# A change to a kernel

A Trainium2 kernel in raw Bass. Each change is traced through the code before it is run; then its result is given, and at the end why.

## The inputs

From the reference program:

~~~python
D_MODEL = 1024
BATCH = 1
SEQ = 2048
DEPTH = 1
SB_HEADS = 8
SB_HEAD_DIM = 64
SB_WIDTH = SB_HEADS * SB_HEAD_DIM
MLA_HEADS = 8
MLA_NOPE_DIM = 64
MLA_ROPE_DIM = 32
MLA_QK_DIM = MLA_NOPE_DIM + MLA_ROPE_DIM
MLA_V_DIM = 64
MLA_WIDTH = MLA_HEADS * MLA_V_DIM
Q_LORA_RANK = 384
KV_LORA_RANK = 256
ROPE_THETA = 10000.0
MIX_WIDTH = SB_WIDTH + MLA_WIDTH
Q_BLOCK = 128
EPS = 1e-6
IN_SIZES = (SB_WIDTH, SB_WIDTH, SB_WIDTH, SB_WIDTH,
            Q_LORA_RANK, KV_LORA_RANK, MLA_ROPE_DIM, MLA_WIDTH)
IN_COLS = sum(IN_SIZES)
kernel_name = "hymba_stickbreaking_mla_adaln"
_drawn_inputs = setup_inputs
def setup_inputs(seed: int = 0) -> dict:
    key = jax.random.key(seed)
    ks = jax.random.split(key, 16)
    D = D_MODEL
    def nrm(k, shape, std):
        return jax.random.normal(k, shape, jnp.float32) * std
    def gain(k, n):
        return 1.0 + 0.01 * jax.random.normal(k, (DEPTH, n), jnp.float32)
    return {
        "x": nrm(ks[0], (BATCH, SEQ, D), 1.0),
        "c": nrm(ks[1], (BATCH, D), 1.0),
        "positions": jnp.broadcast_to(jnp.arange(SEQ, dtype=jnp.int32), (BATCH, SEQ)),
        "w_ada": nrm(ks[2], (DEPTH, D, 3 * D), 0.5 * D ** -0.5),
        "b_ada": nrm(ks[3], (DEPTH, 3 * D), 0.01),
        "norm_w": gain(ks[4], D),
        "w_in": nrm(ks[5], (DEPTH, D, IN_COLS), D ** -0.5),
        "q_lora_norm": gain(ks[6], Q_LORA_RANK),
        "w_uq": nrm(ks[7], (DEPTH, Q_LORA_RANK, MLA_HEADS * MLA_QK_DIM), Q_LORA_RANK ** -0.5),
        "kv_lora_norm": gain(ks[8], KV_LORA_RANK),
        "w_ukv": nrm(ks[9], (DEPTH, KV_LORA_RANK, MLA_HEADS * (MLA_NOPE_DIM + MLA_V_DIM)),
                     KV_LORA_RANK ** -0.5),
        "q_head_norm": gain(ks[10], MLA_QK_DIM),
        "k_head_norm": gain(ks[11], MLA_QK_DIM),
        "w_out": nrm(ks[12], (DEPTH, MIX_WIDTH, D), MIX_WIDTH ** -0.5),
    }
def setup_inputs(seed=0):
    import zlib
    import numpy as np
    out = dict(_drawn_inputs(seed))
    spreads = {}
    factors = {'b_ada': 8.0,
     'norm_w': 8.0,
     'q_lora_norm': 8.0,
     'w_uq': 5.012,
     'kv_lora_norm': 8.0,
     'q_head_norm': 8.0,
     'k_head_norm': 8.0}
    for name, (base, spread) in spreads.items():
        noise = np.random.default_rng([zlib.crc32(name.encode()), seed]).standard_normal(out[name].shape)
        drawn = base * np.exp(spread * noise) if base else spread * noise
        out[name] = __import__('jax').numpy.asarray(drawn.astype(out[name].dtype))
    for name, factor in factors.items():
        out[name] = (out[name] * factor).astype(out[name].dtype)
    return out
~~~

## The kernel

This version passes the check below. Parts that the changes do not touch are left out, as marked.

~~~python
from contextlib import ExitStack
import numpy as np
import concourse.bass as bass
from concourse import mybir
F32 = mybir.dt.float32
F32R = mybir.dt.float32r
I32 = mybir.dt.int32
ALU = mybir.AluOpType
ACT = mybir.ActivationFunctionType
AX = mybir.AxisListType
P = 128
S = 2048
D = 1024
KD = D // P
NB = S // P
H = 8
HD = 64
NOPE, ROPE = 64, 32
QK = NOPE + ROPE
HALF = ROPE // 2
QR, KVR = 384, 256
LAT = QR + KVR
LATC = LAT + ROPE
KQ, KKV = QR // P, KVR // P
EPS = 1e-6
SB_SCALE = HD ** -0.5
MLA_SCALE = QK ** -0.5
MASKED = -1e30
QG = 4
GROUPS = NB // QG
GW = QG * P
TWO_PI = 2 * np.pi
TP1 = 6.28125
TP2 = float(np.float32(TWO_PI - TP1))
TP3 = float(np.float32(TWO_PI - TP1 - TP2))
ROUNDER = 12582912.0
PI_BELOW = 3.1415925
class Stage:
    def __init__(self, nc, ctx, stage):
        self.nc, self.ctx, self.stage, self.sems = nc, ctx, stage, []
        ctx.callback(self.end)
    def end(self):
        self.nc.clear_and_free_semaphores(self.sems)
        self.nc.all_engine_barrier()
    def sb(self, name, shape, dt=F32):
        return self.ctx.enter_context(self.nc.sbuf_tensor(f"{self.stage}_{name}", shape, dt))
    def ps(self, name, shape, dt=F32):
        return self.ctx.enter_context(self.nc.psum_tensor(f"{self.stage}_{name}", shape, dt))
    def sem(self, name):
        self.sems.append(self.nc.alloc_semaphore(f"{self.stage}_{name}"))
        return self.sems[-1]
def reached(eng, sem, count):
    if not isinstance(count, int) or count > 0:
        eng.wait_ge(sem, count)
def make_identity(nc, eng, ident, sem):
    nc.gpsimd.memset(ident[:], 0.0).then_inc(sem, 1)
    eng.wait_ge(sem, 1)
    nc.gpsimd.affine_select(out=ident[:], in_=ident[:], compare_op=ALU.not_equal, fill=1.0, base=0,
# ... lines 59 to 134 stand in the diff
            make_identity(nc, pool, ident, s_ident)
# ... lines 136 to 247 stand in the diff
    with ExitStack() as ctx:
        m = Stage(nc, ctx, "pt")
        s_step = m.sem("step")
        w = [m.sb(f"w{i}", [P, KD, P]) for i in range(2)]
        wh = [m.sb(f"wh{i}", [P, KD, P], F32R) for i in range(2)]
        wl = [m.sb(f"wl{i}", [P, KD, P], F32R) for i in range(2)]
        oh = [m.sb(f"oh{i}", [P, 512], F32R) for i in range(SLOTS)]
        ol = [m.sb(f"ol{i}", [P, 512], F32R) for i in range(SLOTS)]
        sg = [m.sb(f"sg{i}", [P, 512]) for i in range(SLOTS)]
        og = [m.sb(f"og{i}", [P, 512]) for i in range(SLOTS)]
        po = [m.ps(f"po{i}", [P, 512]) for i in range(8)]
        s_w = [m.sem(f"w{i}") for i in range(2)]
        s_wh = m.sem("wh")
        s_wl = m.sem("wl")
        s_mm = m.sem("mm")
        s_one = m.sem("one")
        s_two = m.sem("two")
        s_st = [m.sem(f"st{i}") for i in range(SLOTS)]
        s_gst = [m.sem(f"gst{i}") for i in range(SLOTS)]
        block = ctx.enter_context(nc.Block())
        @block.sync
        def _(sp):
            for b in range(2):
                sp.dma_start(w[b][:], t["w_feat"][b].rearrange("p (k n) -> p k n", k=KD)).then_inc(s_w[b], 16)
            def stores(n, b, gate, blk):
                for q in range(4):
                    sp.wait_ge(s_two, 4 * n + q + 1)
                    sp.sem_inc(s_step, 1)
                    cols = slice(q * 512, (q + 1) * 512)
                    if gate:
                        sp.dma_start(gates[blk, :, cols], og[q][:]).then_inc(s_gst[q], 16)
                    else:
                        sp.dma_start(qkT[0, blk, :, cols], oh[q][:].bitcast(F32)).then_inc(s_st[q], 16)
                        sp.dma_start(qkT[1, blk, :, cols], ol[q][:].bitcast(F32)).then_inc(s_st[q], 16)
            def step(n, b, gate, blk, more):
                if more:
                    sp.wait_ge(s_wl, n + 1)
                    sp.sem_inc(s_step, 1)
                    sp.dma_start(w[b][:], t["w_feat"][n + 2].rearrange("p (k n) -> p k n", k=KD)).then_inc(s_w[b], 16)
                stores(n, b, gate, blk)
            with sp.Fori(0, 4) as i:
                for b in range(2):
                    step(2 * i + b, b, False, 2 * i + b, True)
            with sp.Fori(0, 3) as i:
                for b in range(2):
                    step(8 + 2 * i + b, b, True, 2 * i + b, True)
            for b in range(2):
                step(14 + b, b, True, 6 + b, False)
            for q in range(4):
                sp.wait_ge(s_st[q], 32 * 8 + 16)
                sp.wait_ge(s_gst[q], 16 * 8 + 16)
        @block.scalar
        def _(act):
            def weights(n, b, hb):
                act.wait_ge(s_w[b], 16 * (hb + 1))
                act.wait_ge(s_mm, 4 * n + 4)
                nc.scalar.activation(wh[b][:], w[b][:], ACT.Copy).then_inc(s_wh, 1)
            def first(n, b, gate):
                for q in range(4):
                    act.wait_ge(s_mm, 4 * n + q + 9)
                    if gate:
                        act.wait_ge(s_two, 4 * n + q - 3)
                        nc.scalar.activation(sg[q][:], po[4 * b + q][:], ACT.Sigmoid).then_inc(s_one, 1)
                    else:
                        act.wait_ge(s_st[q], 32 * n + 16)
                        nc.scalar.activation(oh[q][:], po[4 * b + q][:], ACT.Copy).then_inc(s_one, 1)
            for q in range(4):
                act.sem_inc(s_st[q], 16)
            weights(0, 0, 0)
            weights(1, 1, 0)
            with act.Fori(0, 4) as i:
# ... lines 319 to 321 left out
            with act.Fori(0, 3) as i:
# ... lines 323 to 328 left out
        def _(dve):
            def weights(n, b):
                dve.wait_ge(s_wh, n + 1)
                nc.vector.tensor_tensor(wl[b][:], w[b][:], wh[b][:].bitcast(F32), ALU.subtract).then_inc(s_wl, 1)
            def second(n, b, gate):
                for q in range(4):
                    dve.wait_ge(s_one, 4 * n + q + 1)
                    if gate:
                        dve.wait_ge(s_gst[q], 16 * (n - 7))
                        nc.vector.tensor_tensor(og[q][:], po[4 * b + q][:], sg[q][:], ALU.mult).then_inc(s_two, 1)
                    else:
                        nc.vector.tensor_tensor(ol[q][:], po[4 * b + q][:], oh[q][:].bitcast(F32),
                                                ALU.subtract).then_inc(s_two, 1)
            for q in range(4):
                dve.sem_inc(s_gst[q], 16)
            weights(0, 0)
            weights(1, 1)
            with dve.Fori(0, 4) as i:
# ... lines 347 to 349 left out
            with dve.Fori(0, 3) as i:
# ... lines 351 to 356 left out
        def _(pe):
            def products(n, b, wait_banks):
                pe.wait_ge(s_wl, n + 1)
                for q in range(4):
                    if wait_banks:
                        pe.wait_ge(s_two, 4 * n + q - 7)
                    cols = slice(q * 512, (q + 1) * 512)
                    for k in range(KD):
                        nc.tensor.matmul(po[4 * b + q][:], wh[b][:, k, :], hh[:, k, cols], start=(k == 0), stop=False)
                        nc.tensor.matmul(po[4 * b + q][:], wh[b][:, k, :], hl[:, k, cols], start=False, stop=False)
                        mm = nc.tensor.matmul(po[4 * b + q][:], wl[b][:, k, :], hh[:, k, cols], start=False,
                                              stop=(k == KD - 1))
                    mm.then_inc(s_mm, 1)
            pe.sem_inc(s_mm, 8)
            products(0, 0, False)
            products(1, 1, False)
            with pe.Fori(1, NBLK // 2) as i:
                for b in range(2):
                    products(2 * i + b, b, True)
def project_n(nc, t, hT, vS, latS):
    WN = H * HD + LATC
    CH = LATC // 2
    with ExitStack() as ctx:
        m = Stage(nc, ctx, "pn")
        s_step = m.sem("step")
# ... lines 382 to 388 left out
        junk = m.sb("junk", [P, QR])
        gain = m.sb("gain", [P, LAT])
        eps = m.sb("eps", [P, 2])
        power = m.sb("power", [P, 2])
        ssq = [m.sb(f"ssq{i}", [P, 2]) for i in range(2)]
        m2 = [m.sb(f"m2{i}", [P, 2]) for i in range(2)]
        rstd = [m.sb(f"rstd{i}", [P, 2]) for i in range(2)]
        pv = [m.ps(f"pv{i}", [P, 512]) for i in range(2)]
        pl = [[m.ps(f"pl{i}{j}", [P, 512]) for j in range(2)] for i in range(2)]
        s_w = [m.sem(f"w{i}") for i in range(KD)]
        s_wh = m.sem("wh")
        s_wl = m.sem("wl")
        s_gain = m.sem("gain")
        s_const = m.sem("const")
# ... lines 403 to 408 left out
        s_ssq = m.sem("ssq")
        s_m = m.sem("m")
        s_rstd = m.sem("rstd")
# ... lines 412 to 416 left out
        def _(sp):
            for k in range(KD):
                sp.dma_start(w[k][:], t["w_tok"][k * P:(k + 1) * P, :]).then_inc(s_w[k], 16)
            for b in range(2):
                sp.dma_start(hs[b][:].bitcast(F32), hT[b].rearrange("p (l k n) -> p l k n", l=2, k=KD)).then_inc(s_hs[b], 16)
            sp.dma_start(gain[:, 0:QR], t["q_lora_norm"].partition_broadcast(P)).then_inc(s_gain, 16)
            sp.dma_start(gain[:, QR:LAT], t["kv_lora_norm"].partition_broadcast(P)).then_inc(s_gain, 16)
            def step(i, b, more):
                n = 2 * i + b
                if more:
                    sp.wait_ge(s_l, n + 1)
                    sp.sem_inc(s_step, 1)
                    sp.dma_start(hs[b][:].bitcast(F32), hT[n + 2].rearrange("p (l k n) -> p l k n", l=2, k=KD)).then_inc(s_hs[b], 16)
                sp.wait_ge(s_vl, n + 1)
                sp.sem_inc(s_step, 1)
                sp.dma_start(vS[n], vt[b][:].rearrange("p h l d -> p (h l d)").bitcast(F32)).then_inc(s_vst[b], 16)
                sp.wait_ge(s_ln, 2 * n + 6)
                sp.sem_inc(s_step, 1)
                sp.dma_start(latS[n], ln[b][:]).then_inc(s_lst[b], 16)
            with sp.Fori(0, NB // 2 - 1) as i:
# ... lines 437 to 444 left out
        def _(pool):
            nc.gpsimd.memset(power[:], -0.5).then_inc(s_const, 1)
            nc.gpsimd.memset(eps[:], EPS).then_inc(s_const, 1)
            pool.wait_ge(s_const, 2)
            with pool.Fori(0, NB // 2) as i:
                for b in range(2):
                    n = 2 * i + b
                    pool.wait_ge(s_ssq, 2 * n + 3)
                    nc.gpsimd.tensor_tensor(m2[b][:], ssq[b][:], eps[:], ALU.add).then_inc(s_m, 1)
                    pool.wait_ge(s_m, n + 1)
                    nc.gpsimd.tensor_tensor(rstd[b][:], m2[b][:], power[:], ALU.pow).then_inc(s_rstd, 1)
        @block.scalar
        def _(act):
            for k in range(KD):
                act.wait_ge(s_w[k], 16)
                nc.scalar.activation(wh[:, k, :], w[k][:], ACT.Copy).then_inc(s_wh, 1)
            act.sem_inc(s_ln, 4)
            act.sem_inc(s_ssq, 1)
            for b in range(2):
                act.sem_inc(s_vst[b], 16)
                act.sem_inc(s_lst[b], 16)
            with act.Fori(0, NB // 2) as i:
                for b in range(2):
# ... lines 468 to 470 left out
                    nc.scalar.activation(vt[b][:, :, 0, :], pv[b][:].rearrange("p (h d) -> p h d", h=H),
                                         ACT.Copy).then_inc(s_vh, 1)
                    act.wait_ge(s_l, n + 1)
                    act.wait_ge(s_ln, 2 * n + 2)
                    nc.scalar.activation(lat[b][:, 0:CH], pl[b][0][:, 0:CH], ACT.Copy).then_inc(s_lat, 1)
                    nc.scalar.activation(lat[b][:, CH:LATC], pl[b][1][:, 0:CH], ACT.Copy).then_inc(s_lat, 1)
                    act.wait_ge(s_lat, 3 * n + 2)
                    act.wait_ge(s_lst[b], 16 * i + 16)
                    nc.scalar.activation(ln[b][:, LAT:LATC], lat[b][:, LAT:LATC], ACT.Copy).then_inc(s_lat, 1)
                    act.wait_ge(s_ssq, 2 * n + 1)
                    nc.scalar.activation(junk[:], lat[b][:, 0:QR], ACT.Square, scale=QR ** -0.5,
                                         accum_out=ssq[b][:, 0:1]).then_inc(s_ssq, 1)
                    act.wait_ge(s_ssq, 2 * n + 2)
                    nc.scalar.activation(junk[:, 0:KVR], lat[b][:, QR:LAT], ACT.Square, scale=KVR ** -0.5,
                                         accum_out=ssq[b][:, 1:2]).then_inc(s_ssq, 1)
        @block.vector
        def _(dve):
            for k in range(KD):
                dve.wait_ge(s_wh, k + 1)
                nc.vector.tensor_tensor(wl[:, k, :], w[k][:], wh[:, k, :].bitcast(F32),
                                        ALU.subtract).then_inc(s_wl, 1)
            dve.wait_ge(s_gain, 32)
            with dve.Fori(0, NB // 2) as i:
                for b in range(2):
                    n = 2 * i + b
                    dve.wait_ge(s_vh, n + 1)
                    nc.vector.tensor_tensor(vt[b][:, :, 1, :], pv[b][:].rearrange("p (h d) -> p h d", h=H),
                                            vt[b][:, :, 0, :].bitcast(F32), ALU.subtract).then_inc(s_vl, 1)
                    dve.wait_ge(s_lat, 3 * n + 3)
                    dve.wait_ge(s_rstd, n + 1)
                    for j, (a, z) in enumerate(((0, QR), (QR, LAT))):
                        nc.vector.scalar_tensor_tensor(out=ln[b][:, a:z], in0=lat[b][:, a:z],
                                                       scalar=rstd[b][:, j:j + 1], in1=gain[:, a:z],
                                                       op0=ALU.mult, op1=ALU.mult).then_inc(s_ln, 1)
        @block.tensor
        def _(pe):
            def step(n, b, i, wait_banks, first=False):
                pe.wait_ge(s_hs[b], 16 * i + 16)
                if wait_banks:
                    pe.wait_ge(s_vl, n - 1)
                for k in range(KD):
                    if first:
                        pe.wait_ge(s_wl, k + 1)
                    for l, wx in ((0, wh), (1, wh), (0, wl)):
                        mm = nc.tensor.matmul(pv[b][:], hs[b][:, l, k, :], wx[:, k, 0:512],
                                              start=(k == 0 and l == 0 and wx is wh),
                                              stop=(k == KD - 1 and wx is wl))
                mm.then_inc(s_v, 1)
                if wait_banks:
                    pe.wait_ge(s_lat, 3 * n - 4)
                for k in range(KD):
                    for l, wx in ((0, wh), (1, wh), (0, wl)):
                        for j in range(2):
                            mm = nc.tensor.matmul(pl[b][j][:, 0:CH], hs[b][:, l, k, :],
                                                  wx[:, k, 512 + j * CH:512 + (j + 1) * CH],
                                                  start=(k == 0 and l == 0 and wx is wh),
                                                  stop=(k == KD - 1 and wx is wl))
                mm.then_inc(s_l, 1)
            step(0, 0, 0, False, True)
            step(1, 1, 0, False)
            with pe.Fori(1, NB // 2) as i:
                for b in range(2):
                    step(2 * i + b, b, i, True)
def latent(nc, t, latS, qkS, vS):
    NQ = H * QK
    HV = H * HD
    with ExitStack() as ctx:
        m = Stage(nc, ctx, "lat")
        s_step = m.sem("step")
        ident = m.sb("ident", [P, P])
# ... lines 541 to 555 left out
        cc = m.sb("cc", [P, NB, 2, HALF])
# ... lines 557 to 573 left out
        ssq = [m.sb(f"ssq{i}", [P, 2 * H]) for i in range(2)]
        ms = [m.sb(f"ms{i}", [P, 2 * H]) for i in range(2)]
        rstd = [m.sb(f"rstd{i}", [P, 2 * H]) for i in range(2)]
        power = m.sb("power", [P, 2 * H])
        eps = m.sb("eps", [P, 2 * H])
# ... lines 579 to 591 left out
        pt = [m.ps(f"pt{i}", [P, H, P]) for i in range(2)]
        pq = m.ps("pq", [P, 2, 512])
        pk = m.ps("pk", [P, 2, 512])
        s_ident = m.sem("ident")
        s_const = m.sem("const")
# ... lines 597 to 599 left out
        s_w = [m.sem(f"w{i}") for i in range(KQ + KKV)]
# ... lines 601 to 604 left out
        s_hi = m.sem("hi")
        s_lo = m.sem("lo")
        s_mm = m.sem("mm")
# ... lines 608 to 612 left out
        s_ssq = m.sem("ssq")
        s_ms = m.sem("ms")
        s_rstd = m.sem("rstd")
# ... lines 616 to 626 left out
        def use_c(n):
            return n if isinstance(n, int) and n < 2 else 3 * n - 4
        def use_q(n):
            return 3 * n + 3 - (max(0, n - NB + 3) if isinstance(n, int) else 0)
        def bank_q(n, b):
            return pt[use_q(n) % 2] if isinstance(n, int) else pt[1 - b]
        def bank_k(n, b):
            return pt[(use_q(n) + 1) % 2] if isinstance(n, int) else pt[b]
        def steps(eng, step):
            step(0, 0, 0)
            step(1, 1, 0)
            with eng.Fori(1, NB // 2 - 1) as i:
                for b in range(2):
                    step(2 * i + b, b, i)
            step(NB - 2, 0, NB // 2 - 1)
            step(NB - 1, 1, NB // 2 - 1)
        def first(n):
            return isinstance(n, int) and n == 0
        def last(n):
            return isinstance(n, int) and n == NB - 1
        @block.sync
        def _(sp):
            sp.dma_start(posi[:], t["positions"].rearrange("o (n p) -> (o n) p", p=P)).then_inc(s_const, 16)
            sp.dma_start(freq[:], t["inv_freq"].partition_broadcast(P)).then_inc(s_const, 16)
            sp.dma_start(gq0[:], t["q_head_norm"].partition_broadcast(P)).then_inc(s_const, 16)
            sp.dma_start(gk[:], t["k_head_norm"].partition_broadcast(P)).then_inc(s_const, 16)
            for n in range(2):
                sp.dma_start(ln[n][:], latS[n]).then_inc(s_ln[n], 16)
            for j in range(KQ + KKV):
                if j < KQ:
                    sp.dma_start(w[j][:, 0:NQ], t["w_uq"][0, j * P:(j + 1) * P, :]).then_inc(s_w[j], 16)
                else:
                    sp.dma_start(w[j][:], t["w_ukv"][(j - KQ) * P:(j - KQ + 1) * P, :]).then_inc(s_w[j], 16)
            def stores(n, b):
                for which in range(2):
                    sp.wait_ge(s_lo, use_q(n) + which + 1)
# ... lines 663 to 666 left out
            def step(n, b, i):
                if not (isinstance(n, int) and n >= NB - 2):
                    sp.wait_ge(s_kr, n + 1)
                    sp.sem_inc(s_step, 1)
                    sp.dma_start(ln[b][:], latS[n + 2]).then_inc(s_ln[b], 16)
                sp.wait_ge(s_vl, n + 1)
                sp.sem_inc(s_step, 1)
                sp.dma_start(vS[n], vt[b][:].rearrange("p h l d -> p (h l d)").bitcast(F32)).then_inc(s_vst[b], 16)
                if not first(n):
                    stores(n - 1, 1 - b)
# ... lines 677 to 710 left out
        def _(act):
# ... lines 712 to 718 left out
            def latents(n, b, i):
# ... lines 720 to 724 left out
                nc.scalar.activation(sqr[:], ln[b][:, LAT:LATC], ACT.Square, scale=QK ** -0.5,
                                     accum_out=ssr[b][:]).then_inc(s_sqr, 1)
# ... lines 727 to 736 left out
            def squares(n, b, i):
                act.wait_ge(s_mm, 2 * n + 1)
                act.wait_ge(s_red, 2 * n + 1)
                nc.scalar.activation(sqq[:].rearrange("p (j n) -> p j n", j=2), pq[:, :, 0:NQ // 2],
                                     ACT.Square, scale=QK ** -0.5).then_inc(s_sq, 1)
                if not first(n):
                    turned(n - 1, 1 - b, (0,))
                act.wait_ge(s_mm, 2 * n + 2)
                nc.scalar.activation(sqk[:], pk[:, 0, :], ACT.Square, scale=QK ** -0.5).then_inc(s_sq, 1)
                reached(act, s_vst[b], 16 * i)
                nc.scalar.activation(vt[b][:, :, 0, :], pk[:, 1, :].rearrange("p (h d) -> p h d", h=H),
                                     ACT.Copy).then_inc(s_vh, 1)
            def step(n, b, i):
                if not last(n):
                    latents(n + 1, 1 - b, i + b)
                squares(n, b, i)
                if not first(n):
                    turned(n - 1, 1 - b, (1,))
# ... lines 755 to 758 left out
        def _(dve):
# ... lines 760 to 764 left out
            for j in range(KQ + KKV):
                dve.wait_ge(s_wh, j + 1)
                hi, lo, n = (wqh, wql, NQ) if j < KQ else (wkh, wkl, 1024)
# ... lines 768 to 779 left out
            src = ang
            for j, part in enumerate((TP1, TP2, TP3)):
                then(nc.vector.scalar_tensor_tensor(out=red[j][:], in0=turn2[:], scalar=-part, in1=src[:],
                                                    op0=ALU.mult, op1=ALU.add))
                src = red[j]
# ... lines 785 to 805 left out
            def norms(n, b, cos, sin):
# ... lines 807 to 859 left out
            def step(n, b, i):
                col = slice(n, n + 1) if isinstance(n, int) else bass.ds(n, 1)
                cos = cc[:, col].rearrange("p o j f -> p (o j f)")
                sin = ss[:, col].rearrange("p o j f -> p (o j) f")
                if not last(n):
                    latents(n + 1, 1 - b)
                norms(n, b, cos, sin)
                rotate(n, b, cos, sin)
                if not first(n):
                    turned(n - 1, 1 - b, (1,))
                keys(n, b)
# ... lines 871 to 874 left out
        def _(pe):
# ... lines 876 to 879 left out
            def latents(n, b, i):
# ... lines 881 to 885 left out
                for k in range(KQ + KKV):
                    tp = nc.tensor.transpose(pt[b][:, k, :], ln[b][:, k * P:(k + 1) * P], ident[:])
                tp.then_inc(s_t, 1)
            def turned(n, b, parts):
                for which in parts:
                    src = (q2, k2)[which]
# ... lines 892 to 898 left out
                    for h in range(H):
                        tp = nc.tensor.transpose(bank[0:QK, h, :], src[b][:, h, :], ident[:])
                    tp.then_inc(s_t, 1)
            def products(n, b):
# ... lines 903 to 905 left out
                for k in range(KQ):
                    for l, wx in ((ch, wqh), (cl, wqh), (ch, wql)):
                        for j in range(2):
                            mm = nc.tensor.matmul(pq[:, j, 0:NQ // 2], l[b][:, k, :],
# ... lines 910 to 917 left out
                for k in range(KKV):
                    for l, wx in ((ch, wkh), (cl, wkh), (ch, wkl)):
                        for j in range(2):
                            mm = nc.tensor.matmul(pk[:, j, :], l[b][:, KQ + k, :],
# ... lines 922 to 925 left out
            def step(n, b, i):
                if not last(n):
                    latents(n + 1, 1 - b, i + b)
                products(n, b)
                if not first(n):
                    turned(n - 1, 1 - b, (1,))
# ... lines 932 to 935 left out
class Plan:
    SHIFT = sum((NB - r) * P for r in range(QG)) + 4 * GW
    RING = 4
    WHOLE = (3,)
    def __init__(self):
        self.units, self.rows, self.turns, self.groups = [], [], [], []
# ... lines 942 to 959 left out
        self.split = [x % self.RING not in self.WHOLE for x in range(len(self.turns))]
# ... lines 961 to 980 left out
def attend_sb(nc, t, qk, vS, gates, mix):
    plan = Plan()
    U, T, R, G = plan.U, plan.T, plan.R, plan.G
    PAIRS = H // 2
    RING = plan.RING
    PTS = 4
    with ExitStack() as ctx:
        m = Stage(nc, ctx, "sb")
        s_step = m.sem("step")
        ident = m.sb("ident", [P, P])
# ... lines 991 to 998 left out
        half = m.sb("half", [P, GW])
# ... lines 1000 to 1003 left out
        kp = [m.sb(f"kp{i}", [P, S + 1]) for i in range(2)]
        z = [m.ps(f"z{i}", [P, GW]) for i in range(2)]
        pt = [m.ps(f"pt{i}", [P, GW]) for i in range(PTS)]
        po = [m.ps(f"po{i}", [P, GW]) for i in range(2)]
        s_const = m.sem("const")
# ... lines 1009 to 1013 left out
        s_keep = m.sem("keep")
        s_w0 = m.sem("w0")
        s_scan = m.sem("scan")
        s_w = m.sem("w")
        s_t = m.sem("t")
        s_hi = m.sem("hi")
        s_lo = m.sem("lo")
        s_pv = m.sem("pv")
        s_half = m.sem("half")
# ... lines 1023 to 1115 left out
        def _(act):
# ... lines 1117 to 1120 left out
            def unit(it, n):
# ... lines 1122 to 1126 left out
                nc.scalar.activation(kp[row % 2][:, a:b], z[n % 2][:, 0:b - a], ACT.Sigmoid,
                                     scale=-SB_SCALE).then_inc(s_keep, 1)
# ... lines 1129 to 1131 left out
            def turn(it, x):
                if not plan.split[x]:
                    return
                k = it * T + x
                lo = plan.turns[x]["lowest"] * P
                act.wait_ge(s_t, k + 1)
                reached(act, s_pv, k + 1 - RING)
                nc.scalar.activation(wh[x % RING][:, lo:GW], pt[x % PTS][:, lo:GW], ACT.Copy).then_inc(s_hi, 1)
# ... lines 1140 to 1159 left out
        def _(dve):
# ... lines 1161 to 1170 left out
            def turn(it, x):
                lo = plan.turns[x]["lowest"] * P
                if not plan.split[x]:
                    dve.wait_ge(s_t, it * T + x + 1)
                    reached(dve, s_pv, it * T + x + 1 - RING)
                    nc.vector.tensor_copy(wh[x % RING][:, lo:GW], pt[x % PTS][:, lo:GW]).then_inc(s_lo, 1)
                    return
                dve.wait_ge(s_hi, it * plan.splits_to(T) + plan.splits_to(x))
                nc.vector.tensor_tensor(wl[x % RING][:, lo:GW], pt[x % PTS][:, lo:GW], wh[x % RING][:, lo:GW].bitcast(F32),
                                        ALU.subtract).then_inc(s_lo, 1)
            def finish(it, n):
                grp = plan.groups[n]
                g, hb = grp["g"], HD * grp["head"]
                cols = slice(g * GW, (g + 1) * GW)
# ... lines 1185 to 1213 left out
        def _(pe):
            pe.wait_ge(s_constr, 2)
            def unit(it, n):
# ... lines 1217 to 1224 left out
                for k, x in enumerate(("qh", "ql")):
                    mm = nc.tensor.matmul(out, buf[x][hp][:, q], buf["kk"][hp][:, u["a"]:u["z"]], start=(k == 0),
# ... lines 1227 to 1230 left out
            def turn(it, x):
                k, tn = it * T + x, plan.turns[x]
                if tn["first"]:
                    pe.wait_ge(s_w, it * R + plan.groups[tn["group"]]["row"])
                reached(pe, s_lo, k + 1 - PTS)
                for r in range(tn["lowest"], QG):
                    tp = nc.tensor.transpose(pt[x % PTS][:, r * P:(r + 1) * P],
                                             w[tn["g"]][:, r, tn["j"] * P:(tn["j"] + 1) * P], ident[:])
                tp.then_inc(s_t, 1)
# ... lines 1240 to 1273 left out
class Turns:
    AHEAD = 20
    LAG = 3
    WHOLE = 4
# ... lines 1278 to 1308 left out
def attend_mla(nc, t, qkS, vS, gates, mix):
    plan = Turns()
    T, G, AHEAD, LAG = plan.T, plan.G, plan.AHEAD, plan.LAG
    PAIRS = H // 2
    RING = 8
    KP = QK + 1
# ... lines 1315 to 1319 left out
        s_step = m.sem("step")
        ident = m.sb("ident", [P, P])
# ... lines 1322 to 1334 left out
        half = m.sb("half", [P, GW])
        om = m.sb("om", [P, S])
        inv = m.sb("inv", [P, QG])
        scale = m.sb("scale", [P, S])
# ... lines 1339 to 1344 left out
        ps = m.ps("ps", [P, GW])
        pm = m.ps("pm", [P, GW])
        s_const = m.sem("const")
# ... lines 1348 to 1356 left out
        s_row = m.sem("row")
        s_zt = m.sem("zt")
        s_w = m.sem("w")
        s_wh = m.sem("wh")
        s_lo = m.sem("lo")
# ... lines 1362 to 1364 left out
        s_half = m.sem("half")
        s_scale = m.sem("scale")
# ... lines 1367 to 1459 left out
            def low(it, hp, x):
                if not plan.turns[x]["split"]:
                    return
                cols = slice(plan.turns[x]["lowest"] * P, GW)
                i = x % RING
                pool.wait_ge(s_wh, split_turns(x, it, hp))
                reached(pool, s_pv, turns(x, it, hp) + 1 - RING)
                nc.gpsimd.tensor_tensor(wl[i][:, cols], w[i][:, cols], wh[i][:, cols].bitcast(F32),
                                        ALU.subtract).then_inc(s_lo, 1)
# ... lines 1469 to 1560 left out
            def low(it, hp, n):
                if hp == 0:
                    return
                cols = slice(plan.groups[n]["g"] * GW, (plan.groups[n]["g"] + 1) * GW)
                dve.wait_ge(s_mh, pair_groups(n, it) + 1)
                nc.vector.tensor_tensor(ml[n % 2][:], om[:, cols], mh[n % 2][:].bitcast(F32),
                                        ALU.subtract).then_inc(s_ml, 1)
# ... lines 1568 to 1640 left out
        s_step = m.sem("step")
# ... lines 1642 to 1644 left out
        ms = [m.sb(f"ms{i}", [P, 2, KD, P], F32R) for i in range(2)]
# ... lines 1646 to 1649 left out
        s_w = [m.sem(f"w{i}") for i in range(KD)]
# ... lines 1651 to 1653 left out
        s_x = [m.sem(f"x{i}") for i in range(2)]
        s_mm = m.sem("mm")
# ... lines 1656 to 1661 left out
            def load(n, b):
                for l in range(2):
                    for half, mix in ((0, mix_sb), (1, mix_mla)):
                        sp.dma_start(ms[b][:, l, half * KD // 2:(half + 1) * KD // 2, :].bitcast(F32),
                                     mix[l, :, :, bass.ds(n * P, P)].rearrange("k p n -> p k n")).then_inc(s_m[b], 16)
                sp.dma_start(x[b][:], t["x"][0, bass.ds(n * P, P), :]).then_inc(s_x[b], 16)
# ... lines 1668 to 1705 left out
            def step(n, b):
                dve.wait_ge(s_mm, n + 1)
                if not isinstance(n, int):
                    dve.wait_ge(s_o, n - 1)
                nc.vector.tensor_tensor(y[b][:], po[b][:], keep[:], ALU.mult).then_inc(s_y, 1)
# ... lines 1711 to 1717 left out
            def step(n, b, i):
                pe.wait_ge(s_m[b], 64 * i + 64)
                if not isinstance(n, int):
                    pe.wait_ge(s_y, n - 1)
                for k in range(KD):
                    if isinstance(n, int) and n == 0:
                        pe.wait_ge(s_wl, k + 1)
                    for l, wx in ((0, wh), (1, wh), (0, wl)):
                        for j in range(2):
                            mm = nc.tensor.matmul(po[b][:, j * 512:(j + 1) * 512], ms[b][:, l, k, :],
                                                  wx[:, k, j * 512:(j + 1) * 512],
                                                  start=(k == 0 and l == 0 and wx is wh),
                                                  stop=(k == KD - 1 and wx is wl))
                mm.then_inc(s_mm, 1)
# ... lines 1732 to 1739 left out
    hT = scratch("hT", (NB, P, 2 * D))
# ... lines 1741 to 1749 left out
        keep = ctx.enter_context(nc.sbuf_tensor("gate_row", [P, D], F32))
# ... lines 1751 to 1785 left out
~~~

## The check

Each version is built for the chip and then run in the instruction-level simulator with its race detector on. The run must end, and the outputs must be finite and agree with the reference within bounds. A version can fail by a data race, a semaphore race, a deadlock, NaN or inf, wrong values, a read of memory that it has not written, or a refusal by the build. The simulator fills memory that was never written with NaN and refuses most reads of bytes that still belong to an earlier tile. The race detector takes semaphore waits and drains, with what follows from them, as order. Queue order serves between TensorE's matmuls and transposes, except in the row-tile case below; on another engine it does not order a compute instruction's write after an earlier compute instruction's read, whatever the distance. It also counts as data races, when nothing orders them, two engines on one PSUM bank and 32-partition quadrant, reads included; two matmuls from different row tiles of one tiling mode into one bank and quadrant; and two Pool instructions in which different Q7 cores both read or both write the same 16 partitions, the cores being counted from each operand's start partition. A wait on an engine's compute instruction covers its earlier compute instructions. Most reads of SBUF or PSUM bytes last written under another tensor's name are refused, padding included.

## Change 1, to the kernel above

~~~diff
--- before.py
+++ after.py
@@ -59,76 +59,92 @@
                             pattern=[[-1, P]], channel_multiplier=1).then_inc(sem, 1)
 def modulate(nc, t, keep, hh, hl, hT):
     NC = 6
+    NG = NB // 2
+    GT = 2 * P
+    PAIRS = KD // 2
+    ADA = 2 * KD
     with ExitStack() as ctx:
         m = Stage(nc, ctx, "mod")
         s_step = m.sem("step")
         ident = m.sb("ident", [P, P])
-        crow = m.sb("crow", [KD, P])
+        rows = m.sb("rows", [KD + ADA + KD, P])
         csig = m.sb("csig", [P, KD])
         csil = m.sb("csil", [P, KD])
         cbc = m.sb("cbc", [P, KD, P])
+        cols = m.sb("cols", [P, ADA + KD])
+        ada = m.sb("ada", [P, ADA])
+        gain = m.sb("gain", [P, KD])
         wada = [m.sb(f"wada{i}", [P, KD, 512]) for i in range(2)]
-        bada = [m.sb(f"bada{i}", [P, 512]) for i in range(2)]
-        shift = m.sb("shift", [P, D])
-        gain = m.sb("gain", [P, D])
-        x = [m.sb(f"x{i}", [P, D]) for i in range(2)]
+        bgate = m.sb("bgate", [P, D])
+        x = [m.sb(f"x{i}", [P, D]) for i in range(4)]
         junk = m.sb("junk", [P, D], mybir.dt.bfloat16)
-        h0 = [m.sb(f"h0{i}", [P, D]) for i in range(2)]
-        h = [m.sb(f"h{i}", [P, D]) for i in range(2)]
-        normw, gain0 = h
-        ssq = m.sb("ssq", [P, 2])
-        ms = m.sb("ms", [P, 2])
-        rstd = m.sb("rstd", [P, 2])
+        full = [m.sb(f"full{i}", [P, 2, GT]) for i in range(PAIRS)]
+        ssq = m.sb("ssq", [P, 4])
+        ms = m.sb("ms", [P, 4])
+        rstd = m.sb("rstd", [P, 4])
         power = m.sb("power", [P, 1])
         eps = m.sb("eps", [P, 1])
-        pt = [m.ps(f"pt{i}", [P, KD, P]) for i in range(2)]
-        pa = [m.ps(f"pa{i}", [P, 512]) for i in range(2)]
-        pc = m.ps("pc", [P, KD])
+        pt = [m.ps(f"pt{i}", [P, 2, GT]) for i in range(PAIRS)]
+        pc = m.ps("pc", [P, KD + ADA + KD])
+        pa = m.ps("pa", [P, ADA])
+        pg = [m.ps(f"pg{i}", [P, 512]) for i in range(2)]
         s_ident = m.sem("ident")
-        s_c = m.sem("c")
-        s_const = m.sem("const")
+        s_rows = m.sem("rows")
+        s_bgate = m.sem("bgate")
         s_w = [m.sem(f"w{i}") for i in range(2)]
-        s_b = [m.sem(f"b{i}") for i in range(2)]
-        s_x = [m.sem(f"x{i}") for i in range(2)]
+        s_x = [m.sem(f"x{i}") for i in range(4)]
         s_cT = m.sem("cT")
         s_csig = m.sem("csig")
         s_csil = m.sem("csil")
         s_cbc = m.sem("cbc")
         s_ada = m.sem("ada")
+        s_col = m.sem("col")
         s_row = m.sem("row")
-        s_gain = m.sem("gain")
         s_pow = m.sem("pow")
         s_ssq = m.sem("ssq")
         s_ms = m.sem("ms")
         s_rstd = m.sem("rstd")
-        s_h0 = m.sem("h0")
-        s_h = m.sem("h")
+        s_xs = m.sem("xs")
         s_pt = m.sem("pt")
         s_hi = m.sem("hi")
-        s_lo = m.sem("lo")
+        s_full = m.sem("full")
+        s_lo = {0: m.sem("lo_pool"), 1: m.sem("lo_dve")}
         s_out = m.sem("out")
         block = ctx.enter_context(nc.Block())
         wsrc = t["w_ada"].rearrange("o (k p) n -> p (o k) n", p=P)
+        def steps(eng, step):
+            step(0, 0, 0)
+            step(1, 1, 0)
+            with eng.Fori(1, NG // 2 - 1) as i:
+                for b in range(2):
+                    step(2 * i + b, b, i)
+            step(NG - 2, 0, NG // 2 - 1)
+            step(NG - 1, 1, NG // 2 - 1)
+        def is_at(g, value):
+            return isinstance(g, int) and g == value
+        def tokens(g):
+            return slice(g * GT, (g + 1) * GT) if isinstance(g, int) else bass.ds(g * GT, GT)
+        def subtract(eng, g, kp):
+            return eng.tensor_tensor(hl[:, 2 * kp:2 * kp + 2, tokens(g)], full[kp][:],
+                                     hh[:, 2 * kp:2 * kp + 2, tokens(g)].bitcast(F32), ALU.subtract)
         @block.sync
         def _(sp):
-            sp.dma_start(crow[:], t["c"].rearrange("o (k p) -> (o k) p", p=P)).then_inc(s_c, 16)
-            for cc in range(2):
-                sp.dma_start(wada[cc][:], wsrc[:, :, cc * 512:(cc + 1) * 512]).then_inc(s_w[cc], 16)
-                sp.dma_start(bada[cc][:], t["b_ada"][cc * 512:(cc + 1) * 512].partition_broadcast(P)).then_inc(s_b[cc], 16)
-            sp.dma_start(normw[:], t["norm_w"].partition_broadcast(P)).then_inc(s_const, 16)
-            for cc in range(2, NC):
-                sp.wait_ge(s_ada, cc - 1)
+            sp.dma_start(rows[0:KD, :], t["c"].rearrange("o (k p) -> (o k) p", p=P)).then_inc(s_rows, 16)
+            sp.dma_start(rows[KD:KD + ADA, :], t["b_ada"][0:2 * D].rearrange("(k p) -> k p", p=P)).then_inc(s_rows, 16)
+            sp.dma_start(rows[KD + ADA:KD + ADA + KD, :], t["norm_w"].rearrange("(k p) -> k p", p=P)).then_inc(s_rows, 16)
+            for cc in range(NC):
+                if cc >= 2:
+                    sp.wait_ge(s_ada, cc - 1)
                 sp.dma_start(wada[cc % 2][:], wsrc[:, :, cc * 512:(cc + 1) * 512]).then_inc(s_w[cc % 2], 16)
-                sp.wait_ge(s_row, cc - 1)
-                sp.dma_start(bada[cc % 2][:], t["b_ada"][cc * 512:(cc + 1) * 512].partition_broadcast(P)
-                             ).then_inc(s_b[cc % 2], 16)
-            with sp.Fori(0, NB) as i:
-                sp.wait_ge(s_lo, i + 1)
-                sp.sem_inc(s_step, 1)
-                sp.dma_start(hT[i, :, 0:D].rearrange("p (k n) -> p k n", k=KD),
-                             hh[:, :, bass.ds(i * P, P)].bitcast(F32)).then_inc(s_out, 16)
-                sp.dma_start(hT[i, :, D:2 * D].rearrange("p (k n) -> p k n", k=KD),
-                             hl[:, :, bass.ds(i * P, P)].bitcast(F32)).then_inc(s_out, 16)
+            sp.dma_start(bgate[:], t["b_ada"][2 * D:3 * D].partition_broadcast(P)).then_inc(s_bgate, 16)
+            with sp.Fori(0, NG) as g:
+                for parity in range(2):
+                    sp.wait_ge(s_lo[parity], g * (PAIRS // 2) + PAIRS // 2)
+                    sp.sem_inc(s_step, 1)
+                for n in range(2):
+                    for l, src in ((0, hh), (1, hl)):
+                        sp.dma_start(hT[2 * g + n, :, l * D:(l + 1) * D].rearrange("p (k n) -> p k n", k=KD),
+                                     src[:, :, bass.ds((2 * g + n) * P, P)].bitcast(F32)).then_inc(s_out, 16)
             sp.wait_ge(s_out, 32 * NB)
         @block.gpsimd
         def _(pool):
@@ -136,112 +152,135 @@
             nc.gpsimd.memset(power[:], -0.5).then_inc(s_pow, 1)
             nc.gpsimd.memset(eps[:], EPS).then_inc(s_pow, 1)
             pool.wait_ge(s_pow, 2)
-            with pool.Fori(0, NB // 2) as i:
-                for b in range(2):
-                    pool.wait_ge(s_ssq, 2 * i + b + 1)
-                    nc.gpsimd.tensor_tensor(ms[:, b:b + 1], ssq[:, b:b + 1], eps[:], ALU.add).then_inc(s_ms, 1)
-                    pool.wait_ge(s_ms, 2 * i + b + 1)
-                    nc.gpsimd.tensor_tensor(rstd[:, b:b + 1], ms[:, b:b + 1], power[:],
-                                            ALU.pow).then_inc(s_rstd, 1)
-                    pool.wait_ge(s_h0, 2 * i + b + 1)
-                    pool.wait_ge(s_pt, 2 * i + b + 1)
-                    nc.gpsimd.tensor_tensor(h[b][:], h0[b][:], shift[:], ALU.add).then_inc(s_h, 1)
+            def norms(g, b):
+                for n in range(2):
+                    q = 2 * b + n
+                    pool.wait_ge(s_ssq, 2 * g + n + 1)
+                    nc.gpsimd.tensor_tensor(ms[:, q:q + 1], ssq[:, q:q + 1], eps[:], ALU.add).then_inc(s_ms, 1)
+                    pool.wait_ge(s_ms, 2 * g + n + 1)
+                    nc.gpsimd.tensor_tensor(rstd[:, q:q + 1], ms[:, q:q + 1], power[:], ALU.pow).then_inc(s_rstd, 1)
+            def step(g, b, i):
+                if not is_at(g, NG - 1):
+                    norms(g + 1, 1 - b)
+                for kp in range(0, PAIRS, 2):
+                    pool.wait_ge(s_hi, PAIRS * g + kp + 1)
+                    pool.wait_ge(s_full, PAIRS * g + kp + 1)
+                    subtract(nc.gpsimd, g, kp).then_inc(s_lo[0], 1)
+            norms(0, 0)
+            steps(pool, step)
         @block.scalar
         def _(act):
-            act.dma_start(x[0][:], t["x"][0, 0:P, :]).then_inc(s_x[0], 16)
-            act.dma_start(x[1][:], t["x"][0, P:2 * P, :]).then_inc(s_x[1], 16)
+            def load(g, b):
+                for n in range(2):
+                    rows_of = (slice((2 * g + n) * P, (2 * g + n + 1) * P) if isinstance(g, int)
+                               else bass.ds((2 * g + n) * P, P))
+                    act.dma_start(x[2 * b + n][:], t["x"][0, rows_of, :]).then_inc(s_x[2 * b + n], 16)
+            def squares(g, b, i):
+                for n in range(2):
+                    act.wait_ge(s_x[2 * b + n], 16 * i + 16)
+                    reached(act, s_ssq, 2 * g + n)
+                    nc.scalar.activation(junk[:], x[2 * b + n][:], ACT.Square, scale=D ** -0.5,
+                                         accum_out=ssq[:, 2 * b + n:2 * b + n + 1]).then_inc(s_ssq, 1)
+            load(0, 0)
+            load(1, 1)
+            squares(0, 0, 0)
             act.wait_ge(s_cT, 1)
-            nc.scalar.activation(csig[:], pc[:], ACT.Sigmoid).then_inc(s_csig, 1)
-            def square(b, n):
-                act.wait_ge(s_x[b], 16 * n)
-                nc.scalar.activation(junk[:], x[b][:], ACT.Square, scale=D ** -0.5,
-                                     accum_out=ssq[:, b:b + 1]).then_inc(s_ssq, 1)
-            square(0, 1)
-            act.wait_ge(s_ssq, 1)
-            square(1, 1)
-            def split(i, b):
-                act.wait_ge(s_pt, 2 * i + b + 3)
-                nc.scalar.activation(hh[:, :, bass.ds((2 * i + b) * P, P)], pt[b][:],
-                                     ACT.Copy).then_inc(s_hi, 1)
-            with act.Fori(0, NB // 2 - 1) as i:
-                for b in range(2):
-                    act.wait_ge(s_h0, 2 * i + b + 1)
-                    act.dma_start(x[b][:], t["x"][0, bass.ds((2 * i + b + 2) * P, P), :]).then_inc(s_x[b], 16)
-                    split(i, b)
-                    act.wait_ge(s_ssq, 2 * i + b + 2)
-                    square(b, i + 2)
-            for b in range(2):
-                split(NB // 2 - 1, b)
+            nc.scalar.activation(csig[:], pc[:, 0:KD], ACT.Sigmoid).then_inc(s_csig, 1)
+            def step(g, b, i):
+                if not is_at(g, NG - 1):
+                    squares(g + 1, 1 - b, i + b)
+                if is_at(g, 0):
+                    act.wait_ge(s_col, 3)
+                for kp in range(PAIRS):
+                    act.wait_ge(s_pt, PAIRS * g + kp + 1)
+                    for j in range(2):
+                        k = 2 * kp + j
+                        ins = nc.scalar.activation(hh[:, k, tokens(g)], pt[kp][:, j, :], ACT.Identity,
+                                                   scale=gain[:, k:k + 1], bias=ada[:, k:k + 1])
+                    ins.then_inc(s_hi, 1)
+                if not (isinstance(g, int) and g >= NG - 2):
+                    act.wait_ge(s_pt, PAIRS * g + PAIRS)
+                    load(g + 2, b)
+            steps(act, step)
         @block.vector
         def _(dve):
             dve.wait_ge(s_csig, 1)
-            nc.vector.tensor_tensor(csil[:], pc[:], csig[:], ALU.mult).then_inc(s_csil, 1)
+            nc.vector.tensor_tensor(csil[:], pc[:, 0:KD], csig[:], ALU.mult).then_inc(s_csil, 1)
+            nc.vector.tensor_copy(cols[:], pc[:, KD:]).then_inc(s_col, 1)
             dve.wait_ge(s_csil, 1)
             nc.vector.tensor_copy(cbc[:], csil[:].unsqueeze(2).broadcast_to([P, KD, P])).then_inc(s_cbc, 1)
-            dve.wait_ge(s_const, 16)
-            def ada_row(cc):
-                out, o = [(shift, 0), (gain0, 0), (keep, 0)][cc // 2][0], 512 * (cc % 2)
-                dve.wait_ge(s_ada, cc + 1)
-                dve.wait_ge(s_b[cc % 2], 16 * (cc // 2 + 1))
-                nc.vector.tensor_tensor(out[:, o:o + 512], pa[cc % 2][:], bada[cc % 2][:],
-                                        ALU.add).then_inc(s_row, 1)
-            for cc in range(4):
-                ada_row(cc)
-            dve.wait_ge(s_row, 4)
-            nc.vector.scalar_tensor_tensor(out=gain[:], in0=gain0[:], scalar=1.0, in1=normw[:],
-                                           op0=ALU.add, op1=ALU.mult).then_inc(s_gain, 1)
-            dve.wait_ge(s_gain, 1)
-            def scale(i, b):
-                dve.wait_ge(s_rstd, 2 * i + b + 1)
-                dve.wait_ge(s_h, 2 * i + b + 1)
-                nc.vector.scalar_tensor_tensor(out=h0[b][:], in0=x[b][:], scalar=rstd[:, b:b + 1],
-                                               in1=gain[:], op0=ALU.mult, op1=ALU.mult).then_inc(s_h0, 1)
-            def split(i, b):
-                dve.wait_ge(s_hi, 2 * i + b + 1)
-                col = bass.ds((2 * i + b) * P, P)
-                nc.vector.tensor_tensor(hl[:, :, col], pt[b][:], hh[:, :, col].bitcast(F32),
-                                        ALU.subtract).then_inc(s_lo, 1)
-            dve.sem_inc(s_h, 2)
+            def scale(g, b):
+                for n in range(2):
+                    q = 2 * b + n
+                    dve.wait_ge(s_rstd, 2 * g + n + 1)
+                    nc.vector.tensor_scalar(x[q][:], x[q][:], rstd[:, q:q + 1], None, ALU.mult).then_inc(s_xs, 1)
             scale(0, 0)
-            scale(0, 1)
-            with dve.Fori(0, NB // 2 - 1) as i:
-                for b in range(2):
-                    split(i, b)
-                    scale(i + 1, b)
-            for b in range(2):
-                split(NB // 2 - 1, b)
-            for cc in range(4, NC):
-                ada_row(cc)
+            dve.wait_ge(s_ada, 4)
+            dve.wait_ge(s_col, 1)
+            nc.vector.tensor_tensor(ada[:], pa[:], cols[:, 0:ADA], ALU.add).then_inc(s_col, 1)
+            dve.wait_ge(s_col, 2)
+            nc.vector.scalar_tensor_tensor(out=gain[:], in0=ada[:, KD:], scalar=1.0, in1=cols[:, ADA:],
+                                           op0=ALU.add, op1=ALU.mult).then_inc(s_col, 1)
+            dve.wait_ge(s_col, 3)
+            def take(g, kp):
+                dve.wait_ge(s_pt, PAIRS * g + kp + 1)
+                if kp % 2 == 0:
+                    reached(dve, s_lo[0], (PAIRS // 2) * (g - 1) + kp // 2 + 1)
+                for j in range(2):
+                    k = 2 * kp + j
+                    ins = nc.vector.tensor_scalar(full[kp][:, j, :], pt[kp][:, j, :], gain[:, k:k + 1],
+                                                  ada[:, k:k + 1], ALU.mult, ALU.add)
+                ins.then_inc(s_full, 1)
+            def low(g, kp):
+                dve.wait_ge(s_full, PAIRS * g + kp + 1)
+                dve.wait_ge(s_hi, PAIRS * g + kp + 1)
+                subtract(nc.vector, g, kp).then_inc(s_lo[1], 1)
+            def step(g, b, i):
+                if not is_at(g, NG - 1):
+                    scale(g + 1, 1 - b)
+                for kp in range(3):
+                    take(g, kp)
+                low(g, 1)
+                take(g, 3)
+                low(g, 3)
+            steps(dve, step)
+            dve.wait_ge(s_bgate, 16)
+            for cc in range(2):
+                dve.wait_ge(s_ada, 5 + cc)
+                half = slice(cc * 512, (cc + 1) * 512)
+                nc.vector.tensor_tensor(keep[:, half], pg[cc][:], bgate[:, half], ALU.add).then_inc(s_row, 1)
         @block.tensor
         def _(pe):
-            pe.sem_inc(s_pt, 2)
             pe.wait_ge(s_ident, 2)
-            pe.wait_ge(s_c, 16)
-            nc.tensor.transpose(pc[:], crow[:], ident[0:KD, 0:KD]).then_inc(s_cT, 1)
+            pe.wait_ge(s_rows, 48)
+            nc.tensor.transpose(pc[:], rows[:], ident[0:KD + ADA + KD, 0:KD + ADA + KD]).then_inc(s_cT, 1)
+            pe.wait_ge(s_csil, 1)
+            for cc in range(4):
+                pe.wait_ge(s_w[cc % 2], 16 * (cc // 2 + 1))
+                for j in range(4):
+                    for k in range(KD):
+                        mm = nc.tensor.matmul(pa[:, 4 * cc + j:4 * cc + j + 1], wada[cc % 2][:, k, j * P:(j + 1) * P],
+                                              csil[:, k:k + 1], start=(k == 0), stop=(k == KD - 1))
+                mm.then_inc(s_ada, 1)
+            def step(g, b, i):
+                pe.wait_ge(s_xs, 2 * g + 2)
+                for kp in range(PAIRS):
+                    reached(pe, s_hi, PAIRS * (g - 1) + kp + 1)
+                    reached(pe, s_full, PAIRS * (g - 1) + kp + 1)
+                    for j in range(2):
+                        k = 2 * kp + j
+                        for n in range(2):
+                            tp = nc.tensor.transpose(pt[kp][:, j, n * P:(n + 1) * P],
+                                                     x[2 * b + n][:, k * P:(k + 1) * P], ident[:])
+                    tp.then_inc(s_pt, 1)
+            steps(pe, step)
             pe.wait_ge(s_cbc, 1)
-            def ada(cc):
+            for cc in range(4, NC):
                 pe.wait_ge(s_w[cc % 2], 16 * (cc // 2 + 1))
-                if cc >= 2:
-                    pe.wait_ge(s_row, cc - 1)
                 for k in range(KD):
-                    mm = nc.tensor.matmul(pa[cc % 2][:], cbc[:, k, :], wada[cc % 2][:, k, :],
+                    mm = nc.tensor.matmul(pg[cc % 2][:], cbc[:, k, :], wada[cc % 2][:, k, :],
                                           start=(k == 0), stop=(k == KD - 1))
                 mm.then_inc(s_ada, 1)
-            for cc in range(4):
-                ada(cc)
-            def turn(i, b):
-                pe.wait_ge(s_h, 2 * i + b + 3)
-                for k in range(KD):
-                    tp = nc.tensor.transpose(pt[b][:, k, :], h[b][:, k * P:(k + 1) * P], ident[:])
-                tp.then_inc(s_pt, 1)
-            turn(0, 0)
-            turn(0, 1)
-            with pe.Fori(0, NB // 2 - 1) as i:
-                for b in range(2):
-                    pe.wait_ge(s_lo, 2 * i + b + 1)
-                    turn(i + 1, b)
-            for cc in range(4, NC):
-                ada(cc)
 def project_t(nc, t, hh, hl, qkT, gates):
     NBLK = 16
     SLOTS = 4
~~~

### Trace

1. The diff, hunk by hunk.
   - Setup: `rows` [32,128] replaces `crow`. New are `cols`, `ada`, column `gain`, `bgate`, four `x`, four `full` [P,2,256]. PSUM: `pt` ×4, `pc`, `pa`, `pg` ×2. Semaphores: `s_xs`, `s_full`, `s_col`, and two `s_lo`.
   - Sync: three loads into `rows`, six `wada` loads, `bgate`, and `hT` stores per 256-token group.
   - Pool: `norms`, and `subtract` for even `kp`.
   - Act: loads and squares; then Identity with scale `gain` and bias `ada`, from `pt` into `hh`.
   - Vector: silu, `cols`, in-place `scale`, `ada`/`gain`, `take` from `pt` into `full`, odd `subtract`, `keep`.
   - Tensor: one 32-row transpose, column matmuls into `pa`, transposes into `pt`, gate matmuls into `pg`.

2. PSUM space. `pt[kp]` is 2·256·4 = 2048 bytes, one bank each. Four `pt`, `pc`, `pa` and two `pg` make 8 banks, the full 8 a partition has.

3. Does every part of `rows` get written before the transpose? KD+ADA+KD = 8+16+8 = 32 rows; the loads cover 0:8, 8:24 and 24:32. `pe.wait_ge(s_rows, 48)` needs all three full increments, so partial counts cannot satisfy it. `pc` is [128,32], written entirely.

4. Can Act and Vector meet on `pc`? Act reads it for `csig` after `s_cT`. Vector starts with `dve.wait_ge(s_csig, 1)`, which Act's read posts, so both Vector reads of `pc` follow. This bank is ordered.

5. `pa`: for cc 0..3 and j 0..3, each column's 8-matmul group finishes before the next starts. A `start=True` clears the bank's bits, but by then earlier columns are complete and need no further accumulation. Vector reads it after `s_ada` 4, and no write to it follows. `pg[cc]` is read after `s_ada` 5+cc, in its own bank.

6. Does the start-up deadlock? Act runs `squares(0)`, which needs only loads, and Pool `norms(0,0)` follows. Vector computes `csil` after `s_csig`, then `scale(0,0)` waits `s_rstd` 1 and 2, which arrive. PE takes `csil`, runs four `ada` chunks (chunks 2 and 3 loaded after `s_ada` 1 and 2), and then Vector reaches `s_col` 3. Act in step 0 does `squares(1)` and passes `s_col` 3. Nothing circular appears.

7. Loop counts. `squares(g+1, 1-b, i+b)`: step 0 gives group 1 with wait 16; step 1 gives group 2, slot 0, i=1, wait 32, matching `load(2,0)` issued in step 0. For g=4, i=2, b=0: group 5, i=2, wait 48, its third load in slot 1. Last step 7 skips both squares and load. PE waits `s_xs` 2g+2, so 16 at g=7, equal to 8 scales of 2 increments. Sync waits 2g+2 on each `s_lo`, at g=7 16, and each parity gets 2 per group. `s_out` receives 8·4·16 = 512 = 32·16. All agree.

8. Can `x` be overwritten early? `load(g+2, b)` follows `act.wait_ge(s_pt, PAIRS * g + PAIRS)`, after the last transpose of group g. Those transposes follow `s_xs`, hence `s_rstd`, hence the squares. Closed, and the same chain protects `ssq` and `rstd` slots.

9. Write after read on `full`, on Vector's own queue. `take(g,1)` overwrites `full[1]`, read by `low(g-1,1)`. Between them, `low(g-1,3)` waits `s_full` at 4(g-1)+4, posted by `take(g-1,3)`, which comes after `low(g-1,1)`; that wait covers the earlier read. For `full[3]`, `low(g,1)` waits `s_full` 4g+2, posted after `low(g-1,3)`. Even slots are read by Pool: `take(1,0)` waits `s_lo[0]` 1, `take(1,2)` waits 2. All closed.

10. PE overwriting `pt[kp]`: for g=1, kp=0 it waits `s_hi` 1 and `s_full` 1, one from each reader. The write side is ordered after both readers.

11. Are those two readers ordered with each other? Act: `act.wait_ge(s_pt, PAIRS * g + kp + 1)` and then two activations read `pt[kp][:, j, :]`. Vector: `dve.wait_ge(s_pt, PAIRS * g + kp + 1)` and then two `tensor_scalar` read the same `pt[kp][:, j, :]`. At g=0, kp=0 both wait for `s_pt` 1, and both are released by the same transpose. All 128 partitions, so all four quadrants of one bank.

12. Does some other wait separate them? Before its step-0 activations Act waits `s_col` 3, which covers Vector up to `gain`, not `take(0,0)`. `take` for even kp also waits `s_lo[0]` at 2(g-1)+kp/2+1: at g=0, kp=0 that is -1 and skipped, at g=1 it is 1, concerning group 0. That proves Act's `hh` of the previous group for that `kp` is done, not this one. On Vector, `s_hi` of the current group is waited only in `low`, and `low(g,1)` precedes only `take(g,3)`, with value 4g+2, covering kp 0 and 1, not kp 3. Act never waits on `s_full`. So no path joins Act's and Vector's reads of `pt[kp]` in one group, for any kp.

13. The removed code had `dve.wait_ge(s_hi, 2 * i + b + 1)` before Vector touched `pt[b]`, putting its read after Act's. `take` has no counterpart. The Trainium skill's PSUM page states that ScalarE reading and VectorE reading the same bank and quadrant collide, reads included. The check counts such a pair too.

14. Remaining places. Act's Identity writes `hh`, and the subtractions wait `s_hi`; Pool and Vector write disjoint `hl` rows. The [P,1] scale and bias operands are SBUF columns written before `s_col` 3. The scalar pair in `take` shares fp32. Pool touches only SBUF. Nothing here fails earlier.

15. Forecast: the counts terminate, the banks fit and values look consistent, so the unordered Act and Vector reads of each `pt[kp]` are the fault. It is present from group 0 on every schedule, since no wait orders the pair, and a data race is expected as the first report.

Verdict before the run: it fails with a data race (chance of passing: 4 in 100).

### Result

The version failed with a data race.

~~~text
PsumBankConflict: PSUM bank conflict (core 0): Activation READ(mod_pt0) and the earlier DVE READ(mod_pt0) both use PSUM bank 0, partitions 0-31, and nothing orders them: the earlier instruction is DVE instruction #11 and engine Activation is only synchronized with DVE instructions through #7.
Prior Instruction I-611 : DVE TensorScalarPtr out=[dt.float32@mod_full0_set+256:[[512, 128], [1, 256]]] in=[dt.float32@mod_pt0_set+256:[[512, 128], [1, 256]], dt.float32@mod_gain_set+1:[[8, 128], [1, 1]], dt.float32@mod_ada_set+1:[[16, 128], [1, 1]]] op0=AluOpType.mult reverse0=False op1=AluOpType.add reverse1=False apply_transpose=False is_tensor_scalar_addr=False is_scalar_tensor_tensor=False is_tensor_tensor_scan=False negate_second_output=False  update:S[mod_full]++1
Current Instruction I-304 : ACT Activation wait:S[mod_pt]>=1 out=[dt.float32r@h_hi_set:[[16384, 128], [1, 256]]] in=[dt.float32@mod_pt0_set:[[512, 128], [1, 256]], dt.float32@mod_ada_set:[[16, 128], [1, 1]], dt.float32@mod_gain_set:[[8, 128], [1, 1]], 0] func=ActivationFunctionType.Identity 
~~~

## Trying a fix

Steps 11 and 12 found this. DVE #11 is `take(0, 0)`'s second `tensor_scalar` on `mod_pt0`; #7 is the `gain` write behind `s_col` 3, Activation's last order with DVE. Every `take` needs Activation's current-group reads first, which `s_hi` supplies.

~~~diff
--- before.py
+++ after.py
@@ -224,5 +224,5 @@
             dve.wait_ge(s_col, 3)
             def take(g, kp):
-                dve.wait_ge(s_pt, PAIRS * g + kp + 1)
+                dve.wait_ge(s_hi, PAIRS * g + kp + 1)
                 if kp % 2 == 0:
                     reached(dve, s_lo[0], (PAIRS // 2) * (g - 1) + kp // 2 + 1)
~~~

`s_hi` at 4g+kp+1 follows both Activation reads of `pt[kp]`, and Activation's own `s_pt` wait carries the transposes' order to Vector. Tensor still waits on both readers before reuse. The new risk is a cycle, but after `s_col` 3 Activation waits only for transposes, loads and its own squares, and transposes of group g need only group g-1's `take` calls. Counts and space stay unchanged. A hidden fault in the large rewrite remains the main doubt. Chance of passing: 88 in 100.

The patched version passed the check.

The run confirms that the reads are now ordered and the steps end; the patched version was not run on a chip. The patch cures the fault, giving up the overlap of the two reads of one `pt[kp]`. "Every `take` needs Activation's current-group reads first" is too strong: the opposite order would serve. "need only group g-1's `take` calls" is false: transposes also wait for `s_xs` and `s_hi`. The printed code shows no other place to mend.

## Why change 1 failed

The deciding rule is in the message and the check's text, and the PSUM page of the Trainium skill gives it too: two engines on one bank and quadrant collide, reads included.

A chip would be harmed when the reads overlap: that page reports error 1004 and wrong data for colliding reads. The old kernel was protected by Vector's `dve.wait_ge(s_hi, 2 * i + b + 1)`.

The trace in hindsight. The trace's forecast was right; steps 11 and 12 decided it. Step 13 named the removed wait correctly.

Recounted: 2048 bytes per `pt`, eight banks, `s_out` 512, `s_xs` 16, `s_lo` 16, and group 5 waiting for 48 all hold.

The result settles the doubt over hidden ordering between the two reads. The patched version keeps the `s_xs`, `s_lo` and `s_out` counts of step 7, and it passed, so those doubts close too.

To carry over. When a change gives a second engine its own read of a PSUM bank and quadrant that another engine reads, whether or not the bytes are the same, look for a wait that orders the two readers with each other; a shared wait on the producer does not, and reads collide too.
